# A change to a kernel

A Trainium2 kernel in Tile. Each change is traced through the code before it is run; then its result is given, and at the end why.

## The reference

~~~python
import math
import jax
import jax.numpy as jnp
from jax import lax
import numpy as np
D_MODEL = 1024
BATCH = 1
SEQ = 2048
DEPTH = 1
HEAD_DIM = 64
A_Q_HEADS = 8
A_KV_HEADS = 2
A_WINDOW = 128
B_GROUPS = ((128, 1), (512, 4), (2048, 16))
B_HEADS_PER_GROUP = 8
A_WIDTH = A_Q_HEADS * HEAD_DIM
B_WIDTH = B_HEADS_PER_GROUP * HEAD_DIM
N_BRANCHES = 2
N_BUCKETS = 32
MAX_DISTANCE = 1024
REL_HEADS = A_Q_HEADS + len(B_GROUPS) * B_HEADS_PER_GROUP
PROJ_SIZES = (A_WIDTH, A_KV_HEADS * HEAD_DIM, A_KV_HEADS * HEAD_DIM,
              len(B_GROUPS) * B_WIDTH, len(B_GROUPS) * B_WIDTH, len(B_GROUPS) * B_WIDTH,
              A_WIDTH, B_WIDTH, N_BRANCHES * D_MODEL)
IN_WIDTH = sum(PROJ_SIZES)
EPS = 1e-6
NEG_INF = -1e30
kernel_name = "hybrid_gated_window_dilated_attention_block"
def rms_norm(x, gain):
    xf = x.astype(jnp.float32)
    y = xf * lax.rsqrt(jnp.mean(xf * xf, axis=-1, keepdims=True) + EPS)
    return (y * gain.astype(jnp.float32)).astype(x.dtype)
def t5_bucket(rel):
    half = N_BUCKETS // 2
    max_exact = half // 2
    ret = (rel > 0).astype(jnp.int32) * half
    n = jnp.abs(rel)
    nf = jnp.maximum(n, max_exact).astype(jnp.float32)
    large = max_exact + (jnp.log(nf / max_exact) / math.log(MAX_DISTANCE / max_exact)
                         * (half - max_exact)).astype(jnp.int32)
    large = jnp.minimum(large, half - 1)
    return ret + jnp.where(n < max_exact, n, large)
def banded_attention(q, k, v, half_window, stride, bias_table, sink):
    bsz, L, H, dh = q.shape
    KV = k.shape[2]
    G = H // KV
    blk = half_window
    nb = -(-L // blk)
    Lp = nb * blk
    pad = Lp - L
    qb = jnp.pad(q, ((0, 0), (0, pad), (0, 0), (0, 0))).reshape(bsz, nb, blk, KV, G, dh)
    def windows(t):
        tp = jnp.pad(t, ((0, 0), (blk, blk + pad), (0, 0), (0, 0))).reshape(bsz, nb + 2, blk, KV, dh)
        return jnp.concatenate([tp[:, :-2], tp[:, 1:-1], tp[:, 2:]], axis=2)
    kw = windows(k)
    vw = windows(v)
    scores = jnp.einsum('bnqkgd,bnmkd->bkgnqm', qb, kw).astype(jnp.float32)
    qi = jnp.arange(blk)
    mi = jnp.arange(3 * blk)
    rel = mi[None, :] - blk - qi[:, None]
    bias = bias_table[t5_bucket(rel * stride)]
    bias = bias.transpose(2, 0, 1).reshape(KV, G, 1, blk, 3 * blk).astype(jnp.float32)
    blocks = jnp.arange(nb)[:, None, None] * blk
    qpos = blocks + qi[None, :, None]
    kpos = blocks - blk + mi[None, None, :]
    valid = (kpos >= 0) & (kpos < L) & (jnp.abs(kpos - qpos) <= half_window)
    logits = jnp.where(valid, scores + bias, NEG_INF)
    lse = jax.nn.logsumexp(logits, axis=-1)
    if sink is not None:
        lse = jnp.logaddexp(lse, sink.astype(jnp.float32).reshape(KV, G, 1, 1))
    probs = jnp.exp(logits - lse[..., None])
    out = jnp.einsum('bkgnqm,bnmkd->bnqkgd', probs.astype(v.dtype), vw)
    out = out.reshape(bsz, Lp, H, dh)[:, :L]
    lse = lse.transpose(0, 3, 4, 1, 2).reshape(bsz, Lp, H)[:, :L]
    return out, lse
def dilated_group(q, k, v, window, dilation, bias_table):
    bsz, S, H, dh = q.shape
    L = S // dilation
    def to_sub(t):
        return t.reshape(bsz, L, dilation, H, dh).transpose(0, 2, 1, 3, 4).reshape(bsz * dilation, L, H, dh)
    out, lse = banded_attention(to_sub(q), to_sub(k), to_sub(v), window // (2 * dilation),
                                dilation, bias_table, None)
    out = out.reshape(bsz, dilation, L, H, dh).transpose(0, 2, 1, 3, 4).reshape(bsz, S, H, dh)
    lse = lse.reshape(bsz, dilation, L, H).transpose(0, 2, 1, 3).reshape(bsz, S, H)
    return out, lse
def head_rms_norm(t, gain):
    return rms_norm(t, gain)
def setup_inputs(seed: int = 0) -> dict:
    key = jax.random.key(seed)
    ks = jax.random.split(key, 16)
    f32 = jnp.float32
    x = jax.random.normal(ks[0], (BATCH, SEQ, D_MODEL), f32)
    norm_gain = 1.0 + 0.02 * jax.random.normal(ks[1], (DEPTH, D_MODEL), f32)
    w_in = jax.random.normal(ks[2], (DEPTH, D_MODEL, IN_WIDTH), f32) * D_MODEL ** -0.5
    q_norm_a = 1.0 + 0.02 * jax.random.normal(ks[3], (DEPTH, HEAD_DIM), f32)
    k_norm_a = 1.0 + 0.02 * jax.random.normal(ks[4], (DEPTH, HEAD_DIM), f32)
    q_norm_b = 1.0 + 0.02 * jax.random.normal(ks[5], (DEPTH, HEAD_DIM), f32)
    k_norm_b = 1.0 + 0.02 * jax.random.normal(ks[6], (DEPTH, HEAD_DIM), f32)
    sink_a = 0.5 * jax.random.normal(ks[7], (DEPTH, A_Q_HEADS), f32)
    rel_bias = 0.5 * jax.random.normal(ks[8], (N_BUCKETS, REL_HEADS), f32)
    w_branch_a = jax.random.normal(ks[9], (DEPTH, A_WIDTH, D_MODEL), f32) * A_WIDTH ** -0.5
    w_branch_b = jax.random.normal(ks[10], (DEPTH, B_WIDTH, D_MODEL), f32) * B_WIDTH ** -0.5
    b_merge = 0.1 * jax.random.normal(ks[11], (DEPTH, N_BRANCHES, D_MODEL), f32)
    w_out = jax.random.normal(ks[12], (DEPTH, D_MODEL, D_MODEL), f32) * D_MODEL ** -0.5
    return {"x": x, "norm_gain": norm_gain, "w_in": w_in, "q_norm_a": q_norm_a,
            "k_norm_a": k_norm_a, "q_norm_b": q_norm_b, "k_norm_b": k_norm_b,
            "sink_a": sink_a, "rel_bias": rel_bias, "w_branch_a": w_branch_a,
            "w_branch_b": w_branch_b, "b_merge": b_merge, "w_out": w_out}
def reference(x, norm_gain, w_in, q_norm_a, k_norm_a, q_norm_b, k_norm_b, sink_a,
              rel_bias, w_branch_a, w_branch_b, b_merge, w_out):
    bsz, S, D = x.shape
    n_groups = len(B_GROUPS)
    scale = HEAD_DIM ** -0.5
    split_idx = [int(i) for i in np.cumsum(PROJ_SIZES)[:-1]]
    for layer in range(DEPTH):
        h = rms_norm(x, norm_gain[layer])
        proj = h @ w_in[layer]
        qa, ka, va, qb, kb, vb, ga, gb, mg = jnp.split(proj, split_idx, axis=-1)
        qa = head_rms_norm(qa.reshape(bsz, S, A_Q_HEADS, HEAD_DIM), q_norm_a[layer]) * scale
        ka = head_rms_norm(ka.reshape(bsz, S, A_KV_HEADS, HEAD_DIM), k_norm_a[layer])
        va = va.reshape(bsz, S, A_KV_HEADS, HEAD_DIM)
        ya, _ = banded_attention(qa, ka, va, A_WINDOW, 1, rel_bias[:, :A_Q_HEADS], sink_a[layer])
        ya = ya.reshape(bsz, S, A_WIDTH) * jax.nn.silu(ga)
        qb = head_rms_norm(qb.reshape(bsz, S, n_groups, B_HEADS_PER_GROUP, HEAD_DIM), q_norm_b[layer]) * scale
        kb = head_rms_norm(kb.reshape(bsz, S, n_groups, B_HEADS_PER_GROUP, HEAD_DIM), k_norm_b[layer])
        vb = vb.reshape(bsz, S, n_groups, B_HEADS_PER_GROUP, HEAD_DIM)
        outs = []
        lses = []
        for g, (window, dilation) in enumerate(B_GROUPS):
            c0 = A_Q_HEADS + g * B_HEADS_PER_GROUP
            o, l = dilated_group(qb[:, :, g], kb[:, :, g], vb[:, :, g], window, dilation,
                                 rel_bias[:, c0:c0 + B_HEADS_PER_GROUP])
            outs.append(o)
            lses.append(l)
        alpha = jax.nn.softmax(jnp.stack(lses, axis=0), axis=0)
        yb = jnp.sum(alpha[..., None].astype(x.dtype) * jnp.stack(outs, axis=0), axis=0)
        yb = yb.reshape(bsz, S, B_WIDTH) * jax.nn.silu(gb)
        br_a = ya @ w_branch_a[layer]
        br_b = yb @ w_branch_b[layer]
        gates = jax.nn.sigmoid(mg.reshape(bsz, S, N_BRANCHES, D).astype(jnp.float32)
                               + b_merge[layer].astype(jnp.float32)).astype(x.dtype)
        merged = gates[:, :, 0] * br_a + gates[:, :, 1] * br_b
        x = x + merged @ w_out[layer]
    return x
_drawn_inputs = setup_inputs
def setup_inputs(seed=0):
    import zlib
    import numpy as np
    out = dict(_drawn_inputs(seed))
    spreads = {}
    factors = {'norm_gain': 8.0,
     'q_norm_a': 8.0,
     'k_norm_a': 8.0,
     'q_norm_b': 8.0,
     'k_norm_b': 8.0,
     'sink_a': 8.0,
     'rel_bias': 3.027,
     'b_merge': 8.0}
    for name, (base, spread) in spreads.items():
        noise = np.random.default_rng([zlib.crc32(name.encode()), seed]).standard_normal(out[name].shape)
        drawn = base * np.exp(spread * noise) if base else spread * noise
        out[name] = jnp.asarray(drawn.astype(out[name].dtype))
    for name, factor in factors.items():
        out[name] = (out[name] * factor).astype(out[name].dtype)
    return out
~~~

## The kernel

This version passes the check below. Parts that the changes do not touch are left out, as marked.

~~~python
from contextlib import ExitStack
import heapq
import numpy as np
import concourse.bass as bass
import concourse.tile as tile
from concourse import mybir
from concourse.masks import make_identity
# ... lines 8 to 13 stand in the diff
PSUM = bass.MemoryType.PSUM
DRAM = bass.MemoryType.DRAM
S = 2048
D = 1024
NT = S // 128
NCH = D // 128
HD = 64
EPS = 1e-6
DIL = (1, 4, 16)
QKE = 2.0 ** -22
PSC = 2.0 ** 14
VSC = 2.0 ** -20
SX = 2.0 ** 10
SE = S + 256
DCS = (3, 1, 5, 0, 4, 2)
BCS = (0, 4, 1, 5, 2, 6, 3, 7)
def unit_order():
    us = [("A", 0, 0)]
    for p in range(4):
        us.append(("B", p, 1))
        if p == 0:
            us.append(("A", 1, 0))
        us.append(("B", p, 2))
        us.append(("B", p, 0))
    return us
UNITS = unit_order()
NU = len(UNITS)
NPAIR = 8 * NU
EVAC = (0.015, 0.025, 0.099)
NORM = (0.028, 0.136, 0.32, 0.626, 0.744, 0.904, 0.962, 1.033, 1.118)
LS = 2.887
LAGS = {'A': (-0.21, 0.002, 0.019, 0.144, 0.276, 0.337, 0.417), 'B': (-0.156, -0.001, 0.042, 0.169, 0.19, 0.379, 0.525)}
LV = {'A': 1.111, 'B': 1.829}
OUT = 0.007
B_LAST = 0.763
# ... lines 49 to 55 stand in the diff
G_PREP = (5.907, 6.882, 7.102, 7.671, 7.712, 7.812, 7.942)
N_PREP = (6.3, 7.15, 7.753)
B_GAP = (0.25, 0.138, 0.231)
Y_FREE = 0.15
Y_MAX = (0.026, 0.815, 0.839)
X_SQ = (5.098, 1.401, 9.779, 2.051)
X_CH = (9.3, 2.65, 1.024, 0.955, 1.155, 1.305)
X_ST = (1.3, 0.179)
X_G = (7.5, 15.282, 45.87)
X_GP = (2.1, 5.694, 7.094, 7.694, 8.894, 10.194)
X_W = (14.0, 38.0, 48.0, 1.1, 4.8, 5.2, 6.3, 0.6, 50.255)
X_WARM = (24, 16, 16, 16, 12)
X_TH = (0.8, 2.173, 3.5)
T_Y = (2.0, 0.8, 1.6, 1.5, 4.0, 26.0, 0.5, 1.3, 2.1, 1.6, 2.0)
T_P = ((0, 0.0, 0.03), (1, 3.0, 50.0), (2, 56.0, 75.0), (3, 82.0, 102.0), (4, 108.5, 128.3))
T_O = ((0, 62.0, 84.0), (1, 136.4, 154.0), (2, 136.9, 164.6), (3, 183.9, 190.0))
T_G = (143.4, 174.8, 176.0, 177.4)
T_S = (2.0, 11.0, 0.85, 1.6, 0.75, 1.5, 0.9, 1.3, 0.8)
T_H = (157.4, 2.0, 0.02)
T_GATE = (0.1, 0.1, 0.9, 1.0, 1.0)
T_W = (0.3, 5.5, 1.1, 8.5, 0.9, 14.0, 14.7, 16.2, 0.9, 0.8)
T_B = (20.0, 6.5, 1.55, 0.8)
T_BR = (7.0, 0.95, 20.0, 9.0, 34.0)
T_A = (0.3, 0.2, 1.5, 0.8, 1.2)
T_M = (16.0, 14.0, 2.0, 2.0, 1.0)
T_OUT = (0.1, 0.1, 1.431, 2.0)
FILLS = ((2, None, (2, 2, 4, 5)), (3, 0, (8, 9, 10, 12)), (4, 1, (17, 18, 20, 21)), (5, 2, (24, 25, 26, 28)), (6, 3, (32, 35, 37, 38)), (7, 4, (40, 41, 42, 44)), (9, 6, (57, 59, 60, 61)), (10, 7, (64, 65, 66, 68)), (11, 10, (88, 89, 90, 92)), (8, 13, (116, 116, 118, 118)))
XT_BUFS = 14
RING = 576
KQ_COPY = 0.45
V_SLOTS = 14
PT_BUFS = 4
N_BIAS_A = 384
N_BIAS_B = 256
def block_kernel(tc, x, w_units, w_gate, w_mrg, w_brn, w_out, w_bra, gain, qkg, sink, bias_a, bias_b, b_merge, out):
    nc = tc.nc
    V = nc.vector
    A = nc.scalar
    G = nc.gpsimd
    T = nc.tensor
    es = ExitStack()
    cst = es.enter_context(tc.tile_pool(name="cst", bufs=1))
    xs = ExitStack()
    xp = xs.enter_context(tc.tile_pool(name="xp", bufs=1, side="right"))
    wp = es.enter_context(tc.tile_pool(name="wp", bufs=2))
    us = es.enter_context(tc.tile_pool(name="us", bufs=1))
    main = ExitStack()
    sm = main.enter_context(tc.tile_pool(name="sm", bufs=4))
    ubuf = us.tile([128, 192], F32, name="ubuf")
    ucount = [0]
    def ucol():
        ucount[0] += 1
        return ubuf[:, ucount[0] - 1:ucount[0]]
    dr = es.enter_context(tc.tile_pool(name="dr", bufs=1, space=DRAM))
    done = set()
    idf = cst.tile([128, 128], F32, name="idf")
    make_identity(nc, idf[:])
    ones = cst.tile([128, 128], F32, name="ones")
    V.memset(ones[:], 1.0)
    XH = xp.tile([128, NCH, SE], F16, name="XH")
    XL = xp.tile([128, NCH, SE], F16, name="XL")
    gn = cst.tile([128, NCH], F32, name="gn")
    def pow2(mx, name):
        m = sm.tile([128, 1], F32, name="pw_m")
        V.tensor_scalar(m[:], mx, 2.0 ** -14, None, OP.max)
        p = sm.tile([128, 1], F32, name="pw_p")
        V.tensor_scalar(p[:].bitcast(I32), m[:].bitcast(I32), 0x7F800000, None, OP.bitwise_and)
        r = sm.tile([128, 1], F32, name="pw_r")
        V.reciprocal(r[:], p[:])
        s = ucol()
        inv = ucol()
        V.tensor_scalar(s[:], r[:], 2.0 ** 14, None, OP.mult)
        V.tensor_scalar(inv[:], p[:], 2.0 ** -14, None, OP.mult)
        return s, inv
    wtiles = {}
    def raw_tile():
        return wp.tile([128, NCH, 384], F32, name="wraw", bufs=1)
    def w_load(u, parts=(0, 1, 2, 3)):
        if u not in wtiles:
            wtiles[u] = [raw_tile()]
# ... lines 136 to 144 left out
    held = [False, True]
    def norm_sum(sq, n=4):
        if held[0]:
            return None
        held[0] = held[1]
        ps = norm_bank[0]()
        T.matmul(ps[:, 0:n], lhsT=ones[:], rhs=sq, start=True, stop=True)
        return ps[:, 0:n]
    def norm_pow(ps):
        held[0] = False
# ... lines 155 to 165 left out
    def w_square(u, i):
        raw = wtiles[u][0]
        if i == 0:
            wtiles[u] += [wp.tile([128, NCH, 384], F16, name="wh"), wp.tile([128, NCH, 384], F16, name="wl"),
# ... lines 170 to 174 left out
        ps = norm_sum(wtiles[u][3][:])
# ... lines 176 to 179 left out
        raw, wh, wl, ps = wtiles[u]
        s, inv = norm_pow(ps)
        wtiles[u] = [raw, s, inv, wh, wl]
    def w_hi(u, i):
# ... lines 184 to 186 left out
        A.activation(wh[:, c, :n], raw[:, c, :n], AF.Copy, scale=s[:])
# ... lines 188 to 238 left out
    s_p = main.enter_context(tc.tile_pool(name="sp", bufs=3, space=PSUM))
    pt_p = main.enter_context(tc.tile_pool(name="pt", bufs=1, space=PSUM))
    norm_bank = [lambda: pt_p.tile([128, 512], F32, name="pt")]
# ... lines 242 to 244 left out
    def tproj(ps, wh, wl, c0, q, nch=NCH, XHt=XH, XLt=XL, ch0=0):
        for f in tproj_list(ps, wh, wl, c0, q, nch, XHt, XLt, ch0):
            f()
    def tproj_list(ps, wh, wl, c0, q, nch=NCH, XHt=XH, XLt=XL, ch0=0):
# ... lines 249 to 251 left out
        for ch in range(ch0, ch0 + nch):
            for w, xx in ((wh, XHt), (wh, XLt), (wl, XHt)):
                i = len(out)
                out.append(lambda w=w, xx=xx, ch=ch, i=i: T.matmul(
                    ps[:], lhsT=w[:, ch, c0:c0 + 128], rhs=xx[:, ch, ts], start=(i == 0), stop=(i == n - 1)))
        return out
    gw = {}
    def g_load(c, raw=None, parts=(0, 1)):
# ... lines 260 to 263 left out
        gw[c] = [raw]
    def g_gain(c, i):
        v = gw[c][0][:, 4 * i:4 * i + 4, :]
        G.tensor_tensor(v, v, gn[:, 4 * i:4 * i + 4].unsqueeze(2).to_broadcast([128, 4, 128]), OP.mult)
    def g_square(c):
        pool = gp if c > 1 else sp0
        bufs = 1 if c > 1 else 2
        gh = pool.tile([128, NCH, 128], F16, name="gh", bufs=bufs)
        gl = pool.tile([128, NCH, 128], F16, name="gl", bufs=bufs)
        sq = sm.tile([128, 1], F32, name="gsq")
        A.activation(gh[:], gw[c][0], AF.Square, accum_out=sq[:])
        gw[c] += [gh, gl, sq]
    def g_sum(c):
        ps = norm_sum(gw[c][3][:], 1)
        if ps is None:
            return False
        gw[c][3] = ps
    def g_pow(c):
        raw, gh, gl, ps = gw[c]
# ... lines 283 to 285 left out
        gw[c] = (gh, gl, ih, raw, s)
    def g_hi(c):
        gh, gl, ih, raw, s = gw[c]
        A.activation(gh[:], raw, AF.Copy, scale=s[:])
    def g_lo(c):
        gh, gl, ih, raw, s = gw[c]
        V.scalar_tensor_tensor(gl[:], raw, s[:], gh[:], OP.mult, OP.subtract)
        done.add(("g", c))
    def g_step(c, q):
        assert ("g", c) in done
        gh, gl, ih = gw[c][:3]
        m = None if c < 8 else 4 + c
        ps = pj_p.tile([128, 512], F32, name="pj")
        return tproj_list(ps, gh, gl, 0, q), gate_steps(ps, c, q, ih, m)
    def gate_steps(ps, c, q, ih, m):
# ... lines 301 to 308 left out
        def gate():
            if m is None:
                V.scalar_tensor_tensor(th[0][:], th[0][:], 1.0, ps[:], OP.add, OP.mult)
        def store():
# ... lines 313 to 315 left out
        return tanh, gate, store
    heap, seq = [], [0]
    def at(t, f, *args):
        seq[0] += 1
        heapq.heappush(heap, (t, seq[0], f, args))
    now = [0.0]
    def until(t):
        while heap and heap[0][0] <= t:
            now[0], _, f, args = heapq.heappop(heap)
            f(*args)
    def chain(steps):
        steps = sorted(steps, key=lambda e: e[0])
        done = [0]
        def go(k):
            if done[0] < k or steps[k][1](*steps[k][2:]) is False:
                at(now[0] + .04, go, k)
            else:
                done[0] = k + 1
        for k, e in enumerate(steps):
# ... lines 335 to 356 left out
    def x_square(t):
# ... lines 358 to 360 left out
        jk = sp0.tile([128, D], F16, name="jk")
# ... lines 362 to 373 left out
    def x_turn(t, h):
        xps[t, h] = ps = s_p.tile([128, 4, 128], F32, name="s")
        for c in range(4):
            cc = 4 * h + c
            T.transpose(ps[:, c, :], xts[t][:, 128 * cc:128 * cc + 128], idf[:])
    def x_hi(t, h):
        A.activation(XH[:, 4 * h:4 * h + 4, 128 * t:128 * t + 128], xps[t, h][:], AF.Copy)
# ... lines 381 to 400 left out
    def warm(n):
        ps = pv_p.tile([128, 512], F32, name="pv")
        v = ones[:].bitcast(F16)
        for _ in range(n):
            T.matmul(ps[:, 0:256], lhsT=v[:, 0:128], rhs=v, start=True, stop=True)
# ... lines 406 to 435 left out
    for c in range(3):
# ... lines 437 to 439 left out
        chain([(b + X_GP[0] * i, g_gain, c, i) for i in range(2)]
              + [(b + d, f, c) for d, f in zip(X_GP[1:], (g_square, g_sum, g_pow, g_hi, g_lo))])
    at(X_W[0], w_load, 0)
    steps = [(X_W[2] + X_W[4], w_sum, 0), (X_W[2] + X_W[5], w_pow, 0)]
    for i in range(4):
        steps += [(X_W[1] + 1.9 * i, w_gain, 0, i), (X_W[2] + X_W[3] * i, w_square, 0, i),
                  (X_W[2] + X_W[6] + X_W[3] * i, w_hi, 0, i), (X_W[2] + X_W[6] + X_W[7] + X_W[3] * i, w_lo, 0, i)]
    chain(steps)
# ... lines 448 to 468 left out
    wk = main.enter_context(tc.tile_pool(name="wk", bufs=2, reuse_waits="tile"))
# ... lines 470 to 525 left out
    ring = wk.tile([128, 6, 2 * RING], F16, name="kq", bufs=1)
    blocks = [0]
    vring = wk.tile([128, V_SLOTS, 2, 130], F16, name="vt", bufs=1)
    vfree = list(range(V_SLOTS))
    G.memset(vring[:, :, :, HD:HD + 1], 2.0 ** -14)
    class Pair:
# ... lines 532 to 535 left out
        def matmuls(self, i):
# ... lines 537 to 540 left out
            for ch in range(NCH):
                for lhs, rhs in ((h, un.wh), (h, un.wl), (lo, un.wh)):
                    k = len(out)
                    out.append(lambda lhs=lhs, rhs=rhs, ch=ch, k=k: T.matmul(
                        ps[:, :384], lhsT=lhs[:, ch, :], rhs=rhs[:, ch, :], start=(k == 0), stop=(k == 23)))
            return out
        def plan(self, e):
            for i in range(2):
                for d, f in zip(EVAC, (self.evac_qk, self.v_hi, self.v_lo)):
                    at(e[i] + d, f, i)
            steps = (self.square, self.stats, self.newton, self.scale, self.gain, self.hi, self.lo, self.swap, self.turn)
            for d, f in zip(NORM, steps):
                at(e[1] + d, f)
        def evac_qk(self, i):
            if i == 0:
                self.rw = wk.tile([128, 640], F32, name="rw")
            n = self.nh * HD
            A.activation(self.rw[:, n * i:n * i + n], self.ps[i][:, :n], AF.Copy)
        def v_hi(self, i):
# ... lines 560 to 565 left out
            A.activation(vt[:, :nv, 0:HD], psv, AF.Copy, scale=VSC)
# ... lines 567 to 572 left out
        def square(self):
            n = 2 * self.nh * HD
            self.sp = wk.tile([128, 2, 6, 2, HD], F16, name="spl")
            self.sq = self.sp[:].rearrange("p a b c d -> p (a b c d)").bitcast(F32)
# ... lines 577 to 596 left out
        def hi(self):
            n = 2 * self.nh
            self.q = self.rw[:, :n * HD].rearrange("p (s h e) -> p s h e", s=2, e=HD)
            A.activation(self.sp[:, :, :self.nh, 0, :], self.q, AF.Copy)
        def lo(self):
            sp, nh = self.sp, self.nh
            V.tensor_tensor(sp[:, :, :nh, 1, :], self.q, sp[:, :, :nh, 0, :], OP.subtract)
        def swap(self):
            sp, nh, nq = self.sp, self.nh, self.un.nq
            for i in range(2):
                G.tensor_copy(sp[:, i, nh:, :, :], sp[:, i, nq:nh, ::-1, :])
        def turn(self):
            un = self.un
            for i, (r, c) in enumerate(self.subsets):
# ... lines 611 to 613 left out
                nc.sync.dma_start_transpose(out=ring[:, :, o:o + 128], in_=self.sp[:, i].rearrange("p a b c -> p (a b c)"))
                un.kq[r, c] = ring, o
                if un.shift and c % 4 == 0:
                    at(now[0] + KQ_COPY, self.edge, r, c, o)
        def edge(self, r, c, o):
            un = self.un
            if c:
                e = RING * (o < RING) + 512
                A.activation(ring[:, :un.nq, e:e + 64], ring[:, :un.nq, o:o + 64], AF.Copy)
            elif un.n == 4:
                A.activation(ring[:, :, o + 512:o + 576], ring[:, :, o:o + 64], AF.Copy)
                un.kq[r, 4] = ring, o + 512
            else:
                first = wk.tile([128, 6, 64], F16, name="kq0", bufs=1)
                A.activation(first[:], ring[:, :, o:o + 64], AF.Copy)
                un.kq[r, un.n] = first, 0
            if c and c + 4 == un.n:
                A.activation(ring[:, :un.nq, o + 512:o + 576], un.kq[r, un.n][0][:, :un.nq, :], AF.Copy)
    class Item:
# ... lines 633 to 651 left out
        def plan(self, s):
            un = self.un
            steps = (self.room, self.logits, self.maxima, self.exps, self.hi, self.lo, self.turn)
            for d, f in zip(LAGS[un.kind], steps):
# ... lines 656 to 661 left out
        def room(self):
            un, W, w = self.un, self.W, self.width
            pr = wk.tile([128, 768], F32, name="pr")
# ... lines 665 to 669 left out
        def logits(self):
# ... lines 671 to 685 left out
            for j in range(2):
# ... lines 687 to 689 left out
                for kt, k0, k1 in runs:
                    for v in range(2):
                        T.matmul(self.sv[j][:, o:o + k1 - k0], lhsT=q[:, h, qo:qo + 128],
                                 rhs=kt[:, un.nq + kh + v * un.nk, k0:k1], start=(v == 0), stop=(v == 1))
                    o += k1 - k0
        def stat(self, j):
            un = self.un
            if un.kind == "A" or un.g == 0:
                return un.nm[:, self.i, self.h0 + j:self.h0 + j + 1]
            return self.z[:, j, 65:66]
        def maxima(self):
            un, W = self.un, self.W
            if not (un.kind == "A" or un.g == 0):
                self.z = wk.tile([128, 2, 66], F32, name="z", bufs=6)
            for j in range(2):
                V.tensor_tensor_reduce(out=self.pv[:, j, self.p0:self.p0 + W], in0=self.sv[j],
                                       in1=un.bias[:, self.h0 + j, self.b0:self.b0 + W],
                                       scale=ISIG[un.br][:], scalar=3.0e38, op0=OP.add, op1=OP.min,
                                       accum_out=self.stat(j))
        def exps(self):
            for j in range(2):
                v = self.pv[:, j, self.p0:self.p0 + self.W]
                A.activation(v, v, AF.Exp, bias=self.stat(j), scale=-1.0)
        def hi(self):
            n = 2 * len(self.segs)
            self.sp = wk.tile([128, 1536], F16, name="p2", bufs=3)[:, :256 * n]
            A.activation(self.sp[:, :128 * n], self.pr, AF.Copy, scale=PSC)
        def lo(self):
            n = 2 * len(self.segs)
            V.scalar_tensor_tensor(self.sp[:, 128 * n:], self.pr, PSC, self.sp[:, :128 * n], OP.mult, OP.subtract)
        def turn(self):
            n = 2 * len(self.segs)
            pt = wk.tile([128, 1536], F16, name="pt16", bufs=PT_BUFS)[:, :256 * n]
            pt = pt.rearrange("p (a b) -> p a b", b=128)
            nc.sync.dma_start_transpose(out=pt, in_=self.sp)
            self.ph, self.pl = pt[:, :n, :], pt[:, n:, :]
        def values(self):
            un, n = self.un, len(self.segs)
            self.po = pv_p.tile([128, 2, 72], F32, name="pv")
            for j in range(2):
                vh = 0 if un.kind == "A" else j
                for k, (p, c0, w) in enumerate(((self.ph, 0, HD + 1), (self.ph, 66, HD), (self.pl, 0, HD + 1))):
                    for s, key in enumerate(self.segs):
                        T.matmul(self.po[:, j, :w], lhsT=p[:, n * j + s, :], rhs=un.v[key][:, vh, c0:c0 + w],
                                 start=(k == 0 and s == 0), stop=(k == 2 and s == n - 1))
            for r, c in self.segs:
                un.uses[r, c] -= 1
                if not un.uses[r, c]:
                    vfree.append(un.slot[r, c])
        def z_load(self):
            un, q = self.un, self.i // 2
            assert all(("z", un.idx, g, r, i) in done for g in (1, 2) for r in range(DIL[g]) for i in range(16 // DIL[g]))
            un.t[q] = zz = wk.tile([128, 3, 2, 2, 66], F32, name="zz")
            for gg in range(2):
                nc.sync.dma_start(
                    out=zz[:, 1 + gg],
                    in_=zd[un.idx][gg, 256 * q:256 * q + 256, :].rearrange("(b p) (h f) -> p b h f", p=128, h=2))
        def out(self, T0):
            un = self.un
            if un.kind == "A":
                q, b = divmod(self.i, 4)
                if q not in un.t:
                    un.t[q] = wk.tile([128, 4, 4, 66], F32, name="zz")
                A.activation(un.t[q][:, b, self.h0:self.h0 + 2, 0:65], self.po[:, :, 0:65], AF.Copy)
                if b == 3 and self.h0 == 2:
                    a_merge(T0, un, un.t[q], q)
            elif un.g == 0:
                q, b = divmod(self.i, 2)
                A.activation(un.t[q][:, 0, b, :, 0:65], self.po[:, :, 0:65], AF.Copy)
                if b == 1:
                    b_merge_q(T0, un, un.t[q], q)
            else:
                A.activation(self.z[:, :, 0:65], self.po[:, :, 0:65], AF.Copy)
                at(T0 + .1, self.z_store)
        def z_store(self):
            un = self.un
            dst = zd[un.idx][un.g - 1].rearrange("(j d) f -> d j f", d=un.d)[
                self.r, 128 * self.i:128 * self.i + 128, :]
            nc.scalar.dma_start(out=dst, in_=self.z[:].rearrange("p h f -> p (h f)"))
            done.add(("z", un.idx, un.g, self.r, self.i))
    class YPart:
        def __init__(self, chunk, q, y):
            self.chunk, self.q, self.y = chunk, q, y
        def load(self):
            assert ("gt", self.chunk, self.q) in done
# ... lines 775 to 796 stand in the diff
            V.tensor_reduce(ymx[:, k:k + 1], self.o[:], AX.X, OP.max, apply_absolute_value=True)
        def store(self):
            nc.sync.dma_start(out=ytd[self.chunk][:, 512 * self.q:512 * self.q + 512], in_=self.o[:])
        def max1(self):
            self.m = sm.tile([128, 1], F32, name="ym")
            V.tensor_reduce(self.m[:], ymx[:, 4 * self.chunk:4 * self.chunk + 4], AX.X, OP.max)
            V.tensor_tensor(self.m[:], self.m[:], self.m[:], OP.mult)
        def max2(self):
            ps = norm_sum(self.m[:], 1)
            if ps is None:
                return False
            self.m = ps
        def max3(self):
            ys[self.chunk], yi[self.chunk] = norm_pow(self.m)
    def a_merge(t, un, za, q):
        j = un.idx
        nm, den = un.nm[:, 4 * q:4 * q + 4, :], za[:, :, :, 64]
        sh = [128, 4, 4]
        n2, e1, e2 = (sm.tile(sh, F32, name=f"am_{k}", bufs=2) for k in "nef")
        sd = sm.tile(sh, F32, name="am_sd", bufs=2)
        def exponents():
            V.tensor_tensor(n2[:], nm, nsnk[:, 4 * j:4 * j + 4].unsqueeze(1).to_broadcast(sh), OP.min)
            V.tensor_tensor(e1[:], n2[:], nm, OP.subtract)
            V.tensor_tensor(e2[:], n2[:], snk[:, 4 * j:4 * j + 4].unsqueeze(1).to_broadcast(sh), OP.add)
        def exps():
            A.activation(e1[:], e1[:], AF.Exp)
            A.activation(e2[:], e2[:], AF.Exp)
        def factors():
            V.tensor_tensor(sd[:], den, e1[:], OP.mult)
            V.tensor_tensor(sd[:], sd[:], e2[:], OP.add)
            V.reciprocal(sd[:], sd[:])
            V.scalar_tensor_tensor(e1[:], e1[:], un.wsc[:], sd[:], OP.mult, OP.mult)
        def product(c):
            y = wk.tile([128, 4, 2, HD], F32, name="ya")
            hs = slice(2 * c, 2 * c + 2)
            G.tensor_tensor(y[:], za[:, :, hs, 0:HD], e1[:, :, hs].unsqueeze(3).to_broadcast([128, 4, 2, HD]), OP.mult)
            YPart(2 * j + c, q, y[:].rearrange("p b h e -> p b (h e)")).plan(t + A_MERGE[3 + c] + A_MERGE[5])
        for d, f in zip(A_MERGE, (exponents, exps, factors)):
            at(t + d, f)
        for c in range(2):
            at(t + A_MERGE[3 + c], product, c)
    def b_merge_q(t, un, zz, q):
        j = un.idx
        wscs = wb[j].unsqueeze(2).unsqueeze(3).to_broadcast([128, 3, 2, 2])
        nm = zz[:, :, :, :, 65]
        den = zz[:, :, :, :, 64]
        s1 = [128, 2, 2]
        mn, sd = (sm.tile(s1, F32, name=f"bm_{k}", bufs=2) for k in "ns")
        e, ed = (sm.tile([128, 3, 2, 2], F32, name=f"bm_{k}", bufs=2) for k in "ed")
        def collect():
            G.tensor_copy(zz[:, 0, :, :, 65], un.nm[:, 2 * q:2 * q + 2, :])
        def exponents():
            V.tensor_reduce(mn[:], nm.rearrange("p g b h -> p b h g"), AX.X, OP.min)
            V.tensor_tensor(e[:], mn[:].unsqueeze(1).to_broadcast([128, 3, 2, 2]), nm, OP.subtract)
        def exps():
            A.activation(e[:], e[:], AF.Exp)
        def factors():
            V.tensor_tensor(ed[:], e[:], den, OP.mult)
            V.tensor_reduce(sd[:], ed[:].rearrange("p g b h -> p b h g"), AX.X, OP.add)
            V.reciprocal(sd[:], sd[:])
            V.tensor_tensor(e[:], e[:], wscs, OP.mult)
            V.tensor_tensor(e[:], e[:], sd[:].unsqueeze(1).to_broadcast([128, 3, 2, 2]), OP.mult)
        def products():
            for g in range(3):
                zv = zz[:, g, :, :, 0:HD]
                G.tensor_tensor(zv, zv, e[:, g].unsqueeze(3).to_broadcast([128, 2, 2, HD]), OP.mult)
        def sums():
            if q % 2 == 0:
                un.y = wk.tile([128, 4, 128], F32, name="ya")
            y = un.y[:, 2 * (q % 2):2 * (q % 2) + 2, :].rearrange("p b (h e) -> p b h e", e=HD)
            V.tensor_tensor(y, zz[:, 0, :, :, 0:HD], zz[:, 1, :, :, 0:HD], OP.add)
            V.tensor_tensor(y, y, zz[:, 2, :, :, 0:HD], OP.add)
            if q % 2:
                YPart(4 + j, q // 2, un.y).plan(t + B_MERGE[5] * (B_LAST if t > NPAIR + 1 else 1))
        for d, f in zip(B_MERGE, (collect, exponents, exps, factors, products, sums)):
            at(t + d * (B_LAST if t > NPAIR + 1 else 1), f)
    psq = us.tile([128, 16], F32, name="psq")
    pre = {}
    def window(u):
        v = raw_tile()[:].rearrange("p a b -> p (a b)")
# ... lines 877 to 883 left out
        A.activation(v, v, AF.Square, accum_out=psq[:, 2 * k + half:2 * k + half + 1])
# ... lines 885 to 893 left out
        ps = pj_p.tile([128, 512], F32, name="pj")
# ... lines 895 to 897 left out
    for u in range(NU + 1):
        t = 8 * u
        steps = [(t + W_STEP[0] + B_GAP[0] * i, w_load, u + 1, (i,)) for i in range(4)]
        for i in range(4):
            steps += [(t + W_STEP[2] - W_STEP[6] + W_STEP[3] * i, w_gain, u + 1, i),
# ... lines 903 to 905 left out
        chain(steps + [(t + d, f, u + 1) for d, f in zip(W_MAX, (w_sum, w_pow))])
    for c, u, slots in FILLS:
# ... lines 908 to 915 left out
        chain([(t + G_PREP[1] + .1 * i, g_gain, c, i) for i in range(2)]
              + [(t + d, f, c) for d, f in zip(G_PREP[2:], (g_square, g_sum, g_pow, g_hi, g_lo))])
# ... lines 918 to 931 left out
    while t < NPAIR or heap or any(k >= t for k in fill):
        u, j = divmod(t, 8)
        steps = [(f, args) for f, *args in fill.pop(t, [])]
        if u < NU:
# ... lines 936 to 942 left out
            e = [t + 3.9 / (7.8 + 5.2 * len(steps)), t + 7.8 / (7.8 + 5.2 * len(steps))]
# ... lines 944 to 954 left out
        streams += [(5.2 / (7.8 * (u < NU) + 5.2 * len(steps)), f, None, args) for f, args in steps]
# ... lines 956 to 976 left out
    held[1] = False
    norm_bank[0] = lambda: ps_p.tile([128, 512], F32, name="fps")
    wtp = fin.enter_context(tc.tile_pool(name="wt", bufs=1))
    wt = [wtp.tile([128, 7, 4, 512], F16, name=f"wt{k}") for k in range(2)]
# ... lines 981 to 999 left out
    def y_hi(c, q):
        A.activation(YS[q][0][:, c, :], ygs[c, q], AF.Copy, scale=ys[c][:])
# ... lines 1002 to 1042 left out
    mtd = [dr.tile([4, 128, 7, 4, 2, 128], F16, name=f"mtd{k}") for k in range(2)]
    bw, ms = {}, {}
    def split(hi, lo, v, scale):
        return (lambda: A.activation(hi, v, AF.Copy, scale=scale[:]),
# ... lines 1047 to 1072 left out
    def br_tiles(i):
        n = 384 if i < 2 else 256
        bw[i] += [wp.tile([128, NCH, n], F16, name=k) if i < 2 else f2b.tile([128, NCH, n], F16, name=k, bufs=1)
                                   for k in ("wh", "wl")]
    def br_split(i, c):
        raw, wh, wl = bw[i]
        A.activation(wh[:, c, :], raw[:, c, :], AF.Copy, scale=rho[c][:])
# ... lines 1080 to 1087 left out
    def gate_pair(n, q):
# ... lines 1089 to 1093 left out
        for k in range(2):
# ... lines 1095 to 1098 left out
            def store(g=g, k=k):
# ... lines 1100 to 1102 left out
            at(e + T_GATE[4], store)
# ... lines 1104 to 1119 left out
    def x_sums(t, c):
# ... lines 1121 to 1124 left out
        def hi(v, i):
            A.activation(xsum(i, c)[0], v, AF.Copy, scale=0.25)
# ... lines 1127 to 1130 left out
        steps = ((whole, v1, c, 1024), (whole, v2, c + 4, 1024), (V.tensor_tensor, v2, v1, v2, OP.add), (hi, v2, 0),
# ... lines 1132 to 1134 left out
        for k, (f, *args) in enumerate(steps):
            at(t + T_S[2] * k, f, *args)
    tw = {}
    def w_sums(t, n):
        u = NU + 1 + n
        def begin():
# ... lines 1141 to 1143 left out
            t2 = [yq.tile([128, 512], F32, name="yq")[:].bitcast(F16).rearrange("p (b c d) -> p b c d", b=2, c=4) for _ in range(2)]
# ... lines 1145 to 1149 left out
            for k, (b, o, x, y) in enumerate(((T1, o1, b12, b11), (T3, o3, b22, b12), (T2, o2, b22, o1), (N4, o4, b21, o2))):
# ... lines 1151 to 1155 left out
                at(now[0] + (T_S[3] if n else .72) * k, lambda o=o, x=x, y=y: V.tensor_tensor(o, x, y, OP.subtract))
                at(now[0] + T_S[3] * k + T_S[4], lambda h=h, o=o, q4=q4: A.activation(h, o, AF.Copy, scale=q4[:]))
                at(now[0] + T_S[3] * k + T_S[5], low)
        at(t, begin)
    def gate_group(n):
# ... lines 1161 to 1176 left out
        def products(ps, x, bl):
            mm = []
            for ch in range(4):
                for k, w in ((0, 0), (1, 0), (0, 1)):
                    i = len(mm)
                    mm.append(lambda ch=ch, k=k, w=w, i=i: T.matmul(
                        ps[:], lhsT=weight(bl, ch)[w], rhs=xblock(x, ch)[k], start=(i == 0), stop=(i == 11)))
            return mm
        def copy(o, ps, scale):
            A.activation(o, whole(ps), AF.Copy, scale=scale)
# ... lines 1187 to 1190 left out
        def gate(o, v, k, q, late):
            at(now[0] + late, lambda: A.activation(o, v, AF.Tanh, bias=bmh[:, 8 * k + dc:8 * k + dc + 1], scale=ims[n][:]))
            at(now[0] + late + T_S[6], lambda: nc.sync.dma_start(out=whole(mgd[2 * dc + k][:, 512 * q:512 * q + 512]), in_=o))
        def two(ps):
            d = tile_()
            plus(d, ps, a, 1.0)
            gate(d, d, 0, 0, T_S[8])
        steps = ((A11, B11, lambda ps: copy(a, ps, 1.0)), (A12, B21, two), (S1, T1, lambda ps: copy(b, ps, 16.0)),
                 (S2, T2, lambda ps: (plus(c, ps, a, 16.0), add(a, b, c))),
                 (S3, T3, lambda ps: (plus(c, ps, c, 16.0), add(b, b, c), gate(b, b, 1, 2, T_S[7]))),
                 (S4, B22, lambda ps: (plus(a, ps, a, 4.0), gate(a, a, 1, 0, T_S[8]))),
                 (A22, N4, lambda ps: (plus(c, ps, c, 4.0), gate(c, c, 0, 2, T_S[8]))))
        for k, (x, bl, f) in enumerate(steps):
# ... lines 1204 to 1229 left out
    def y_tiles():
        YS[0] = [y0.tile([128, 8, 512], F16, name=f"Y0{k}") for k in range(2)]
# ... lines 1232 to 1252 left out
    for q, pool in ((1, yp), (2, yp2)):
        YS[q] = [pool.tile([128, 8, 512], F16, name=f"Y{q}{k}") for k in range(2)]
    gates, kept = {}, {}
    def a_blocks(t0, ch, qp):
        a11, a21, a12, a22 = kept[ch, qp], kept[ch, qp + 2], kept[ch + 4, qp], kept[ch + 4, qp + 2]
        t = f2.tile([128, 512], F32, name="ms", bufs=1)[:]
        def store(mm, b):
# ... lines 1260 to 1262 left out
        def put(b, v):
            mm = f2.tile([128, 4, 2, 128], F16, name="mm", bufs=4)
# ... lines 1265 to 1268 left out
            at(now[0] + T_A[4], store, mm, b)
            yield
        V.tensor_tensor(t, a21, a22, OP.add)
        after = {1: (a21, a11, a21, OP.subtract), 2: (t, t, a11, OP.subtract), 4: (a12, a12, t, OP.subtract)}
# ... lines 1273 to 1282 left out
    def m_load(pool, g, bufs):
        assert all(("m", g // 4, ch, b) in done for ch in range(4) for b in range(7))
        ms[g] = pool.tile([128, 7, 4, 2, 128], F16, name="M", bufs=bufs)
# ... lines 1286 to 1307 left out
    steps = [(0, 0), (1, 0), (2, 0), (0, 2), (1, 2), (3, 0), (2, 2), (3, 2)] + [(i, q) for p in (4, 6) for q in (0, 2) for i in (p, p + 1)]
    steps += [(i, q) for p in (0, 4) for q in (1, 3) for i in range(p, p + 4)]
    t = clock[0]
    for k in range(3):
        at(t + T_H[2] + T_Y[9] * k, gate_load, BCS[steps[k][0]], steps[k][1])
# ... lines 1313 to 1317 left out
    for k, (i, q) in enumerate(steps):
        e = branch_pair(i, BCS[i], q)
        if k + 3 < len(steps):
            at(e + T_GATE[3], gate_load, BCS[steps[k + 3][0]], steps[k + 3][1])
# ... lines 1322 to 1329 left out
        if k == 13:
            YS[3] = [y0.tile([128, 8, 512], F16, name=f"Y0{j}") for j in range(2)]
# ... lines 1332 to 1348 left out
    def product_list(ps, a, b, m, cols=slice(0, 512)):
        mm = []
        for ch in range(4):
            for k, w in ((0, 0), (0, 1), (1, 0)):
                i = len(mm)
                mm.append(lambda ch=ch, k=k, w=w, i=i: T.matmul(
                    ps[:, :cols.stop - cols.start], lhsT=m[:, a, ch, k, :], rhs=wt[w][:, b, ch, cols], start=(i == 0), stop=(i == 11)))
        return mm
    def group(g):
# ... lines 1358 to 1361 left out
        def copy(p, ps):
            A.activation(p[:], ps[:], AF.Copy, scale=i_o[:])
# ... lines 1364 to 1367 left out
        def store(i, h):
            nc.sync.dma_start(out=out[128 * g + 1024 * i:128 * g + 1024 * i + 128, 512 * h:512 * h + 512],
                              in_=xr[g, i, h][:])
        later = ((A11, B11, lambda ps: (copy(p1, ps), add(x11, p1))),
                 (S1, T1, lambda ps: (copy(p5, ps), add(x12, p5), add(x22, p5))),
                 (S2, T2, lambda ps: (plus(u2, ps, p1), add(x12, u2))),
                 (S3, T3, lambda ps: (plus(u3, ps, u2), add(x21, u3), add(x22, u3), store(1, 1))),
                 (A12, B21, lambda ps: (plus(x11, ps, x11), store(0, 0))),
                 (S4, B22, lambda ps: (plus(x12, ps, x12), store(0, 1))),
                 (A22, N4, lambda ps: (plus(x21, ps, x21), store(1, 0))))
# ... lines 1378 to 1421 left out
def _layout(x, norm_gain, w_in, q_norm_a, k_norm_a, q_norm_b, k_norm_b, sink_a, rel_bias,
# ... lines 1423 to 1443 left out
    return [x[0], w_units, w_gate, w_mrg, w_brn, wo, w_bra, norm_gain.reshape(NCH, 128).T, qkg, sink_a, bias_a, bias_b, bm]
_INS = ["x", "w_units", "w_gate", "w_mrg", "w_brn", "w_out", "w_bra", "gain", "qkg", "sink", "bias_a", "bias_b", "b_merge"]
def kernel(**inputs):
# ... lines 1447 to 1450 left out
    for name, a in zip(_INS, _layout(**{k: np.asarray(v) for k, v in inputs.items()})):
        a = np.ascontiguousarray(a)
        arrays[f"in_{name}_dram"] = a
        args.append(nc.dram_tensor(f"in_{name}_dram", a.shape, mybir.dt.from_np(a.dtype), kind="ExternalInput").ap())
    args.append(nc.dram_tensor("out_0_dram", (S, D), F32, kind="ExternalOutput").ap())
# ... lines 1456 to 1459 left out
~~~

## The check

Each version is built for the chip and then run in the instruction-level simulator with its race detector on. The run must end, and the outputs must be finite and agree with the reference within bounds. A version can fail by a data race, a semaphore race, a deadlock, NaN or inf, wrong values, a read of memory that it has not written, or a refusal by the build. The simulator fills memory that was never written with NaN and refuses most reads of bytes that still belong to an earlier tile. Tile gives a tile its slot at its first write; tiles of one tag take their slots in the order in which the code first writes them, while other ready work may be reordered; a deadlock over slots is found when the kernel is built. The race detector takes semaphore waits and drains, with what follows from them, as order. Queue order serves between TensorE's matmuls and transposes, except in the row-tile case below; on another engine it does not order a compute instruction's write after an earlier compute instruction's read, whatever the distance. It also counts as data races, when nothing orders them, two engines on one PSUM bank and 32-partition quadrant, reads included; two matmuls from different row tiles of one tiling mode into one bank and quadrant; and two Pool instructions in which different Q7 cores both read or both write the same 16 partitions, the cores being counted from each operand's start partition. A wait on an engine's compute instruction covers its earlier compute instructions. Most reads of SBUF or PSUM bytes last written under another tensor's name are refused, padding included.

## Change 1, to the kernel above

~~~diff
--- before.py
+++ after.py
@@ -8,6 +8,7 @@
 F32 = mybir.dt.float32
 F16 = mybir.dt.float16
 I32 = mybir.dt.int32
+U16 = mybir.dt.uint16
 AF = mybir.ActivationFunctionType
 OP = mybir.AluOpType
 AX = mybir.AxisListType
@@ -49,7 +50,7 @@
 DRAIN = 0.8
 A_MERGE = (0.085, 0.258, 0.51, 0.671, 1.503, 0.761)
 B_MERGE = (-0.037, 0.133, 0.333, 0.507, 0.665, 1.053)
-Y_PART = (-0.097, 0.483, 0.709, 0.893, 0.943)
+Y_PART = (-0.097, 0.483, 0.53, 0.78, 0.84, 0.893, 0.943)
 GATE = (-0.123, -0.064, 0.329)
 W_STEP = (0.1, 0.465, 1.9, 0.445, 4.197, 0.146, 0.342)
 W_MAX = (3.762, 3.892)
@@ -775,22 +776,23 @@
             self.o = gp.tile([128, 512], F32, name="yo", bufs=3)
             nc.sync.dma_start(out=self.o[:], in_=gtd[self.chunk][:, 512 * self.q:512 * self.q + 512])
         def plan(self, t):
-            steps = [(t + d, f) for d, f in zip(Y_PART, (self.load, self.turn, self.gate, self.top, self.store))]
+            steps = [(t + d, f) for d, f in zip(Y_PART, (self.load, self.halves, self.turn, self.join, self.gate, self.top, self.store))]
             if self.q == 3:
-                steps += [(t + Y_PART[3] + d, f) for d, f in zip(Y_MAX, (self.max1, self.max2, self.max3))]
+                steps += [(t + Y_PART[5] + d, f) for d, f in zip(Y_MAX, (self.max1, self.max2, self.max3))]
             chain(steps)
+        def halves(self):
+            self.sp = wk.tile([128, 1536], F16, name="p2", bufs=3)
+            v = self.y.rearrange("p b c -> p (b c)").bitcast(U16).rearrange("p (c k) -> p k c", k=2)
+            A.activation(self.sp[:, :1024].bitcast(U16).rearrange("p (k c) -> p k c", k=2), v, AF.Copy)
         def turn(self):
-            if held[0]:
-                return False
-            held[0] = True
-            self.ps = pt_p.tile([128, 512], F32, name="pt")
-            for b in range(4):
-                T.transpose(self.ps[:, 128 * b:128 * b + 128], self.y[:, b, :], idf[:])
-        def free(self):
-            held[0] = False
+            self.pt = wk.tile([128, 1536], F16, name="pt16", bufs=PT_BUFS)
+            nc.sync.dma_start_transpose(out=self.pt[:, :1024].rearrange("p (a b) -> p a b", b=128), in_=self.sp[:, :1024])
+        def join(self):
+            self.yt = self.y.rearrange("p b c -> p (b c)")
+            v = self.yt.bitcast(U16).rearrange("p (c k) -> p k c", k=2)
+            A.activation(v, self.pt[:, :1024].bitcast(U16).rearrange("p (k c) -> p k c", k=2), AF.Copy)
         def gate(self):
-            at(now[0] + Y_FREE, self.free)
-            V.scalar_tensor_tensor(self.o[:], self.ps[:], gw[self.chunk][2][:], self.o[:],
+            V.scalar_tensor_tensor(self.o[:], self.yt, gw[self.chunk][2][:], self.o[:],
                                    OP.mult, OP.mult)
         def top(self):
             k = 4 * self.chunk + self.q
~~~

### Trace

1. Hunks, in order.
 - `U16 = mybir.dt.uint16`: a new dtype name.
 - `Y_PART`: five offsets become seven; the last two stay 0.893 and 0.943.
 - `plan`: seven steps; the maximum chain starts from `Y_PART[5]`.
 - `halves`: ScalarE reads `self.y` as 16-bit words into tag `p2` (bufs 3).
 - `turn`: a DMA transpose on the sync queue into tag `pt16` (bufs 4) replaces four TensorE transposes into PSUM tag `pt`.
 - `join`: ScalarE writes back into `self.y`.
 - `free` and the `held` lock go; `gate` reads `self.yt` in SBUF instead of PSUM.

2. Timing constants. `zip(Y_PART, (load, halves, turn, join, gate, top, store))` gives load -0.097, halves 0.483, turn 0.53, join 0.78, gate 0.84, top 0.893, store 0.943. `top` was `Y_PART[3]` = 0.893 and is now index 5, again 0.893, so `max1` starts where it did. `chain` sorts the steps and will not run step k while `done[0] < k`, so the code order holds. Consistent.

3. Shapes in `halves`. `self.y` is [128, 4, 128] F32; flattened it is 512 columns, and as U16 it is 1024. `"p (c k) -> p k c", k=2` gives [128, 2, 512]: k=0 is the low half of each word, k=1 the high half. The destination `self.sp[:, :1024]` is F16, bitcast at equal width, and viewed `(k c)` as [128, 2, 512]. All 1024 columns that the DMA later reads are written. Columns 1024 to 1535 are neither written nor read.

4. Does ScalarE keep the bits? `AF.Copy` on a U16 view converts an integer of 0 to 65535 to fp32 and back. The Trainium skill gives ScalarE FP32 internal compute, and every integer below 2^24 is exact there. Both operands are seen as U16, so an F16 reading of the halves never occurs on this engine. The steps are two elements on one side and one on the other, all within dim 0's partition. The start of the k=1 view is two bytes into a word, legal for a 2-byte dtype in SBUF. Exact.

5. The transpose. Existing use: `pt.rearrange("p (a b) -> p a b", b=128)` from a 2D F16 input of 256·n columns; n=4 is already 1024. Here the output is [128, 8, 128] from [128, 1024], a 2-byte type, 128 partitions, an SBUF destination and an issue from sync. Block a = 4·k + b receives input columns 128·a to 128·a+127: out[p, 4k+b, tok] = half k of y[tok, b, p]. First block: a=0, low halves of b=0. Middle: a=4, high halves of b=0. Last: a=7, high halves of b=3.

6. `join`. The input view `(k c)` has c = 128·b + tok. The output is `(c k) -> p k c` over the same flat U16 view of y. Word c thus gets low half from k=0 and high half from k=1: `yt[p, 128*b + tok]` = y[tok, b, p]. The removed code gave `ps[:, 128*b + tok]` = y[tok, b, p]. Same matrix, bit for bit.

7. Could join overwrite y while halves still reads it? join reads `self.pt`, which the DMA writes after reading `self.sp`, which halves writes. Tile tracks these through the tiles, and the chain halves, DMA, join orders read before overwrite. `gate` on VectorE then reads `yt`, tracked as a read after a write on the same tile and under its own name.

8. Do NaN patterns arise? Low halves of fp32 words, seen as F16, hold all-ones exponents in about one of 32 words. The DMA has F16 on both ends and no cast, and a plain transpose moves 2-byte elements; no arithmetic engine reads `p2` or `pt16` of this part as F16. Whether the simulator judges a DMA's source by value is not stated in the Trainium skill. This stays open as a risk; the printed lines compute nothing on these values.

9. Is `self.y.rearrange` a legal call for both callers? `a_merge` passes an access pattern, `y[:].rearrange(...)`. `b_merge_q` passes `un.y`, a tile without `[:]`; the old code only indexed it. Other printed lines write `[:]` before `rearrange`. Handles do accept `rearrange` for tensors, yet for a tile no printed line shows it. A remaining build risk, not a finding.

10. Slots of `p2` and `pt16`. An A unit's item turns at 0.417, and if `LV` (1.111) is the lag to values, a `pt16` tile lives about 0.69 of a slot; for B, 0.525 to 1.829. At about four A or two B items per slot that is near three live tiles of four. The Y tile holds one from 0.53 to 0.78. A shortage makes the DMA wait for an older item's `values`, and those matmuls need that older tile and V blocks, not the Y result. `p2` frees at its DMA. The emission loop is partly left out, but no printed line closes a cycle.

11. Tag `ya`, bufs 2, is now held until gate instead of the transposes. A: products at 0.671 and 1.503; gates at 0.671+0.761+0.84 = 2.272 and 3.104; the next q's first product comes about 2 slots later, near 2.671, after the first gate. B: the tile is begun at an even q and gated 0.84 after the odd q's sums; the next begins about one slot after those sums. Two tiles suffice in either case.

12. Removed lock. `held[0]` also guards `norm_sum`, whose bank is the `pt` tile. `turn` no longer takes that tile, so only `norm_sum` sets the flag and `norm_pow` clears it. PSUM `pt` (bufs 1) has fewer users. `gate` now waits on join instead of the transposes.

13. `gate` operands. `self.yt` and `self.o` are both [128, 512] F32 in SBUF from partition 0, so VectorE has two SBUF inputs in one quadrant. The scalar `gw[...][2][:]` is unchanged. `self.o` is in place elementwise with equal input and output patterns, as before. Legal.

14. Transpose streams. The Trainium skill warns that two transposing streams in flight corrupt both outputs. The printed transposes, K/Q, P and now Y, are all issued from `nc.sync`, hence one stream, and Tile serialises different ones. No conflict.

15. Weighing. Layout, exactness, ordering and slots close. The riskiest new access is join's in-place write to `self.y`, closed by the read of `self.pt[:, :1024]`, which ties it behind the DMA and halves. Open are the arbitrary F16 patterns in the DMA, the bare-tile `rearrange`, and slot pressure in unseen loop lines. The forecast is a pass.

Verdict before the run: it passes the check (chance of passing: 66 in 100).

### Result

The version produced NaN or inf.

~~~text
NonfiniteError: p2_2498 has 2102 nan elements, 1.60369873046875%
~~~

## Trying a fix

Step 8 left this open. 2102 at 1.60369873046875% means 131072 elements, 128 by 1024: the part's `p2` columns. About 65536/32 = 2048 NaN patterns were due among the low halves. `turn` must move them under an integer dtype, so both its tiles become `U16`.

~~~diff
--- before.py
+++ after.py
@@ -782,14 +782,14 @@
             chain(steps)
         def halves(self):
-            self.sp = wk.tile([128, 1536], F16, name="p2", bufs=3)
+            self.sp = wk.tile([128, 1536], U16, name="p2", bufs=3)
             v = self.y.rearrange("p b c -> p (b c)").bitcast(U16).rearrange("p (c k) -> p k c", k=2)
-            A.activation(self.sp[:, :1024].bitcast(U16).rearrange("p (k c) -> p k c", k=2), v, AF.Copy)
+            A.activation(self.sp[:, :1024].rearrange("p (k c) -> p k c", k=2), v, AF.Copy)
         def turn(self):
-            self.pt = wk.tile([128, 1536], F16, name="pt16", bufs=PT_BUFS)
+            self.pt = wk.tile([128, 1536], U16, name="pt16", bufs=PT_BUFS)
             nc.sync.dma_start_transpose(out=self.pt[:, :1024].rearrange("p (a b) -> p a b", b=128), in_=self.sp[:, :1024])
         def join(self):
             self.yt = self.y.rearrange("p b c -> p (b c)")
             v = self.yt.bitcast(U16).rearrange("p (c k) -> p k c", k=2)
-            A.activation(v, self.pt[:, :1024].bitcast(U16).rearrange("p (k c) -> p k c", k=2), AF.Copy)
+            A.activation(v, self.pt[:, :1024].rearrange("p (k c) -> p k c", k=2), AF.Copy)
         def gate(self):
             V.scalar_tensor_tensor(self.o[:], self.yt, gw[self.chunk][2][:], self.o[:],
~~~

Both ends of the transpose are now 16-bit integers, which have no NaN patterns, and the two ScalarE copies see the same words as before. Tile sizes stay at 3072 bytes per partition, so the tags need no more space. The new risk is a transpose that refuses `U16`, since the other printed ones use F16. The slots and the in-place `join` have not yet been run to the end. Chance of passing: 75 in 100.

The patched version passed the check.

The run confirms that the build and the simulator accept `U16` in the transpose and that the slots and the in-place `join` hold. The patch quiets the check: the same bits move as before, with no order added and nothing given up. It retypes both tiles whole, so the run does not tell a tile's dtype from an access's, nor prove either tile's new dtype alone; the patched version was not run on a chip.

## Why change 1 failed

The simulator judges a DMA source by value as floats where it is read through an F16 view, as `self.sp[:, :1024]` is in `turn`, though the transpose only moves bits; that it does so here comes from the message, which names `p2` and no instruction, and from the repair. Before the change, TensorE transposed `self.y` as F32, so its halves were never F16 values.

The Trainium skill's DMA page describes reordering with no cast on this path, so a chip would likely only move the bits. It lists only bf16 and fp16 as dtypes for the ucode transpose, so the simulator's pass does not show that a chip takes `U16` there.

The trace in hindsight. Step 8 reached the place and left it. It noted that "The DMA has F16 on both ends", then argued that no arithmetic engine reads the tile as F16, and left the simulator's judgement open "as a risk". The assumption was that only arithmetic makes a NaN count.

The code showed a contrast: `halves` and `join` both put `.bitcast(U16)` on the F16 tiles, and `turn` between them has none. The check lists NaN or inf among the failures, so by the step's own count this deserved first place instead of a mention in the weighing.

Step 9's doubt about `un.y` without `[:]` is settled: the patched version keeps `self.y.rearrange`, and it built and ran. The slots of step 10 are unchanged there too, and it passed.

To carry over. When raw bit pieces of fp32 words are stored in an F16 tile, check the dtype of the view through which every access reads, DMA transposes included: the simulator judges a DMA source's values as floats where that view is F16, which is the tile's declared dtype only without a bitcast, even when the DMA only moves bits.
